# A change to a kernel

A Trainium2 kernel in raw Bass. Each change is traced through the code before it is run; then its result is given, and at the end why.

## The inputs

From the reference program:

~~~python
D_MODEL = 1024
BATCH = 1
SEQ = 512
DEPTH = 1
GRID_W = 64
MEM_LEN = 256
HEAD_DIM = 64
N_Q_HEADS = D_MODEL // HEAD_DIM
N_KV_HEADS = 4
GQA_GROUP = N_Q_HEADS // N_KV_HEADS
Q_WIDTH = N_Q_HEADS * HEAD_DIM
KV_WIDTH = N_KV_HEADS * HEAD_DIM
N_FOURIER_GROUPS = 4
FOURIER_GROUP_DIM = 128
FOURIER_WIDTH = N_FOURIER_GROUPS * FOURIER_GROUP_DIM
IN_WIDTH = Q_WIDTH + 2 * KV_WIDTH + FOURIER_WIDTH + 2 * D_MODEL
ROPE_AXIS_DIM = HEAD_DIM // 2
ROPE_THETA = 10000.0
Q_BLOCK = 128
N_CROSS_HEADS = 4
CROSS_HEAD_DIM = 64
CROSS_WIDTH = N_CROSS_HEADS * CROSS_HEAD_DIM
D_FF = 2816
RMS_EPS = 1e-6
kernel_name = "hybrid_fnet_axial_gqa_macaron_encoder"
_drawn_inputs = setup_inputs
def setup_inputs(seed: int = 0) -> dict:
    key = jax.random.key(seed)
    ks = iter(jax.random.split(key, 32))
    f32 = jnp.float32
    def dense(shape):
        return jax.random.normal(next(ks), (DEPTH,) + shape, f32) * (shape[0] ** -0.5)
    def gain(shape):
        return 1.0 + 0.1 * jax.random.normal(next(ks), shape, f32)
    return {
        "x": jax.random.normal(next(ks), (BATCH, SEQ, D_MODEL), f32),
        "mem": jax.random.normal(next(ks), (BATCH, MEM_LEN, D_MODEL), f32),
        "g_ffn1": gain((DEPTH, D_MODEL)),
        "w1_gate": dense((D_MODEL, D_FF)),
        "w1_up": dense((D_MODEL, D_FF)),
        "w1_down": dense((D_FF, D_MODEL)),
        "g_mix": gain((DEPTH, D_MODEL)),
        "w_in": dense((D_MODEL, IN_WIDTH)),
        "q_gain": gain((DEPTH, HEAD_DIM)),
        "k_gain": gain((DEPTH, HEAD_DIM)),
        "w_fourier_branch": dense((FOURIER_WIDTH, D_MODEL)),
        "w_attn_branch": dense((Q_WIDTH, D_MODEL)),
        "w_out": dense((D_MODEL, D_MODEL)),
        "g_cross": gain((DEPTH, D_MODEL)),
        "g_mem": gain((DEPTH, D_MODEL)),
        "w_cq": dense((D_MODEL, CROSS_WIDTH)),
        "w_ck": dense((D_MODEL, CROSS_WIDTH)),
        "w_cv": dense((D_MODEL, CROSS_WIDTH)),
        "w_co": dense((CROSS_WIDTH, D_MODEL)),
        "g_ffn2": gain((DEPTH, D_MODEL)),
        "w2_gate": dense((D_MODEL, D_FF)),
        "w2_up": dense((D_MODEL, D_FF)),
        "w2_down": dense((D_FF, D_MODEL)),
        "g_final": gain((D_MODEL,)),
    }
def setup_inputs(seed=0):
    import zlib
    import numpy as np
    out = dict(_drawn_inputs(seed))
    spreads = {}
    factors = {'q_gain': 8.0, 'k_gain': 8.0, 'g_cross': 5.5, 'g_mem': 3.931, 'g_ffn2': 5.153}
    for name, (base, spread) in spreads.items():
        noise = np.random.default_rng([zlib.crc32(name.encode()), seed]).standard_normal(out[name].shape)
        drawn = base * np.exp(spread * noise) if base else spread * noise
        out[name] = __import__('jax').numpy.asarray(drawn.astype(out[name].dtype))
    for name, factor in factors.items():
        out[name] = (out[name] * factor).astype(out[name].dtype)
    return out
~~~

## The kernel

This version passes the check below. Parts that the changes do not touch are left out, as marked.

~~~python
from contextlib import ExitStack
import numpy as np
import concourse.bass as bass
from concourse import mybir
ACT = mybir.ActivationFunctionType
ALU = mybir.AluOpType
AX = mybir.AxisListType
F32 = mybir.dt.float32
F32R = mybir.dt.float32r
P = 128
TOKENS = 512
D_MODEL = 1024
D_TILES = D_MODEL // P
MEM_LEN = 256
HEAD_DIM = 64
N_HEADS = 16
N_KV = 4
N_CROSS = 4
# ... lines 19 to 21 left out
PAIRS = D_TILES // 2
GROUPS = 4
EPS = 1e-6
# ... lines 25 to 27 left out
CHUNK = D_TILES * COLS
# ... lines 29 to 33 left out
C_IN = C_DOWN1 + 4 * PAIRS
# ... lines 35 to 43 left out
def encoder_block(nc, xT, memT, stream, gains, head_gains, rope, channel_dft, identity, outT):
    with ExitStack() as ctx:
        base = -(-nc.sbuf_base // 32) * 32
        def at(name, shape, kib, dt=F32):
            return nc.alloc_sbuf_tensor_at(name, shape, dt, offset=base + int(kib * KIB))
# ... lines 49 to 58 left out
        SM = 68
# ... lines 60 to 64 left out
        head_gain = at("head_gain", [P, 8], SM + 2.75)
        ch_raw = at("ch_raw", [P, 2 * P], SM + 3)
        ch_hi = at("ch_hi", [P, 2 * P], SM + 4, F32R)
        ch_lo = at("ch_lo", [P, 2 * P], SM + 5, F32R)
        row_max = at("row_max", [P, 2, 4], SM + 6)
        T = SM + 6.25
        newton = at("newton", [P, TOKENS], T + 2)
        neg_half = at("neg_half", [P, TOKENS], T + 4)
# ... lines 73 to 76 left out
        up_t = at("up_t", [P, 2, TOKENS], T + 8)
        V = T + 12
        x_hi = at("x_hi", [P, D_TILES, TOKENS], V, F32R)
        x_lo = at("x_lo", [P, D_TILES, TOKENS], V + 16, F32R)
        ff_hi = at("ff_hi", [P, FF_TILES, TOKENS], V + 32, F32R)
        ff_lo = at("ff_lo", [P, FF_TILES, TOKENS], V + 76, F32R)
        kq = at("kq", [P, 10, TOKENS], V + 32)
        v_t = at("v_t", [P, 2, TOKENS], V + 52)
# ... lines 85 to 91 stand in the diff
        hsq_hi = at("hsq_hi", [P, 2, TOKENS], V + 104, F32R)
        hsq_lo = at("hsq_lo", [P, 2, TOKENS], V + 108, F32R)
        hneg_half = at("hneg_half", [P, 2, TOKENS], V + 112)
        hrsq = at("hrsq", [P, 2, TOKENS], V + 116)
# ... lines 96 to 122 stand in the diff
            v_shape = [P, keys // P, 3 * HEAD_DIM]
            v_kib = keys // P * 0.75
# ... lines 125 to 141 stand in the diff
        final_t = at("final_t", [P, D_TILES, TOKENS], V)
        ps_a, ps_b, ps_c, ps_d = (psum(f"ps_{c}") for c in "abcd")
        stat = ps_d[:, 1, :]
        x_loaded = [sem(f"x_loaded{i}") for i in range(PAIRS)]
        gains_loaded = sem("gains_loaded")
        consts_loaded = sem("consts_loaded")
        rope_loaded = sem("rope_loaded")
        mem_loaded = sem("mem_loaded")
        first_half = {step: sem(f"first_half_{step}") for step in ("loaded", "hi", "lo")}
        stored = sem("stored")
        consts_set = sem("consts_set")
        ch_hi_made, ch_lo_made = sem("ch_hi_made"), sem("ch_lo_made")
# ... lines 154 to 156 left out
        chunk_used = sem("chunk_used")
        FREE = 1
        def sems(tag, *steps):
            return {step: sem(f"{tag}_{step}") for step in steps}
        norm_sems = sems("norm", "h_new0", "h_new1", "tile0", "x_hi", "squared", "x_lo", "summed", "stat",
# ... lines 162 to 164 left out
        class Norm:
            def __init__(self, earlier, earlier_updates, earlier_tile0):
                self.before = {step: norm_adds.get(step, 1) * earlier for step in norm_sems}
# ... lines 168 to 171 left out
            def at(self, step, value):
                return norm_sems[step], value + self.before[step]
        norms = {"ffn1": Norm(0, 0, 0), "mix": Norm(1, 0, 0), "cross": Norm(2, 1, 1), "ffn2": Norm(3, 2, 2),
# ... lines 175 to 177 left out
        pr = sems("proj", "out", "v_turned", "v_tok", "y_full", "y_hi", "f_hi", "f_lo", "a_full",
                  "a_hi", "a_lo")
        hd = sems("head", "sq", "sq_hi", "sq_lo", "stat", "neg_half", "root", "y_sq", "t_mul", "factor",
                  "scaled", "shuffled", "mul", "roped")
        mm = sems("mem", "squared", "sum", "stat", "neg_half", "root", "newton", "factor", "normed", "hi", "lo")
# ... lines 183 to 191 left out
        def convert_hi(act, b, q, cols=CHUNK, first=False):
            act.wait_ge(raw_loaded[b], 16 * q + 16)
            if not first:
                act.wait_ge(chunk_used, 2 * q + b - 1)
            nc.scalar.activation(w_hi[b][:, 0:cols], raw[b][:, 0:cols], ACT.Copy).then_inc(w_hi_made, 1)
        def convert_lo(dve, b, q, cols=CHUNK):
            dve.wait_ge(w_hi_made, 2 * q + b + 1)
            nc.vector.tensor_tensor(w_lo[b][:, 0:cols], raw[b][:, 0:cols],
                                    w_hi[b][:, 0:cols].bitcast(F32), ALU.subtract).then_inc(w_lo_made, 1)
# ... lines 201 to 210 left out
        pipes = (ps_a, ps_b)
        y_pipes = (ps_c, ps_d, ps_a, ps_b)
        dft_pipes = (ps_c, ps_b)
        co_banks = [ps[:, m, :] for ps in (ps_a, ps_b, ps_c, ps_d) for m in range(2)]
        class Attention:
# ... lines 216 to 220 left out
                self.s = sems(tag, "consts", "k_hi", "k_all", "v_hi", "v_all", "q_hi", "q_hi2", "q_lo", "s_full",
                              "row_max", "diag", "shift", "shift_in", "st_full", "p", "p_hi0", "p_hi1", "p_lo", "pv",
                              "log_denom", "inv_denom", "o")
            def kv(self, i):
                return self.buffers[i // self.per_kv % len(self.buffers)]
            def half(self, i):
                return slice(HEAD_DIM * (i % 2), HEAD_DIM * (i % 2) + HEAD_DIM)
        main = Attention("main", N_HEADS, TOKENS, kq[:, 2:10, :], kq[:, 2:10, :], kq[:, 0:2, :], v_tok[:, :, :],
                         kv_main, N_HEADS // N_KV, p_main)
        cross = Attention("crossatt", N_CROSS, MEM_LEN, cross_q[:, :, :], cross_o[:, :, :], cross_k[:, :, :],
                          cross_v[:, :, :], kv_cross, 1, p_cross)
        LOW, HIGH = slice(0, HEAD_DIM), slice(HEAD_DIM, P)
# ... lines 233 to 240 left out
        def _(sp):
# ... lines 242 to 255 left out
            half = CHUNK // 2
            sp.dma_start(raw[0][:, 0:half], stream[0, :, 0:half]).then_inc(first_half["loaded"], 16)
            for p in range(PAIRS):
                sp.dma_start(h[:, 2 * p:2 * p + 2, :], xT[:, 2 * p:2 * p + 2, :]).then_inc(x_loaded[p], 16)
                if p == 1:
                    sp.dma_start(raw[0][:, half:], stream[0, :, half:]).then_inc(raw_loaded[0], 16)
# ... lines 262 to 269 left out
            sp.wait_ge(chunk_used, C_BRANCH + 4 * (PAIRS - 1) + 1)
            sp.dma_start(mem[:, :, :], memT).then_inc(mem_loaded, 16)
# ... lines 272 to 275 left out
            for ready, first_tile, end in ((out_ready, 0, 2), (out_ready, 2, 4), (pool_out, DVE_TILES, 7),
                                           (out_ready, 4, DVE_TILES), (pool_out, 7, D_TILES)):
                sp.wait_ge(ready, end - (DVE_TILES if ready is pool_out else 0))
                sp.dma_start(outT[:, first_tile:end, :], final_t[:, first_tile:end, :]).then_inc(stored, 16)
# ... lines 280 to 294 stand in the diff
                    .then_inc(hd["mul"], 1)
                nc.gpsimd.tensor_tensor(rotated[:, :, :], normed[:, :, :], wide(rope_cos[:, :]), ALU.mult)\
                    .then_inc(hd["mul"], 1)
# ... lines 298 to 307 stand in the diff
                for i in range(at_.heads):
                    for j in range(at_.pairs):
                        two = slice(2 * j, 2 * j + 2)
                        pool.wait_ge(at_.s[f"p_hi{j}"], i + 1)
                        minus(p_lo[i % 2][:, two, :], at_.p_raw[:, two, :], p_hi[i % 2][:, two, :])\
                            .then_inc(at_.s["p_lo"], 1)
                    g = i // 4 + 1
                    if at_ is main and g < N_KV and i % 4 in (0, 2):
                        k1, k2, v1, v2 = at_.buffers[g % 2]
                        pool.wait_ge(at_.s["p_lo"], 2 * i + 2)
                        if i % 4 == 0:
                            pool.wait_ge(at_.s["k_hi"], 3 * (g + 1))
                            minus(k1[HIGH, :], at_.k_tiles[at_.half(g), g // 2, :], k1[at_.half(g), :])\
                                .then_inc(at_.s["k_all"], 1)
                            pool.wait_ge(at_.s["k_all"], g + 1)
                        else:
                            pool.wait_ge(at_.s["v_hi"], 2 * (g + 1))
                            values = at_.v_rows[:, :, HEAD_DIM * g:HEAD_DIM * (g + 1)]
# ... lines 326 to 335 stand in the diff
                pool.wait_ge(*n.at("squared", d + 1))
                pool.wait_ge(*n.at("summed", d + 1))
                nc.gpsimd.tensor_tensor(square_sum[:, :], square_sum[:, :], squares[d % 2][:, :], ALU.add)\
                    .then_inc(n["summed"], 1)
            pool.wait_ge(*norms["final"].at("factor", 1))
            pool.wait_ge(gained, D_TILES - DVE_TILES)
            for d in range(DVE_TILES, D_TILES):
                nc.gpsimd.tensor_tensor(final_t[:, d, :], final_t[:, d, :], row_factor[:, :], ALU.mult)\
                    .then_inc(pool_out, 1)
        @block.scalar
        def _(act):
            def copy(out, in_, scale=1.0):
                return nc.scalar.activation(out, in_, ACT.Copy, scale=scale)
            def high(n, gain_row, d, ready):
                act.wait_ge(*ready)
                copy(x_hi[:, d, :], h[:, d, :], gain[:, gain_row, d:d + 1]).then_inc(n["x_hi"], 1)
            def square(n, d, m, ready):
                act.wait_ge(*ready)
                act.wait_ge(*n.at("summed", d))
                nc.scalar.activation(squares[m][:, :], h[:, d, :], ACT.Square).then_inc(n["squared"], 1)
# ... lines 356 to 359 left out
            def inverse_root(out, neg_half_mean):
                return nc.scalar.activation(out, neg_half_mean, ACT.Abs_reciprocal_sqrt, scale=-2.0)
            def root(n, then=None):
                act.preload_act_table(ACT.Abs_reciprocal_sqrt)
                act.wait_ge(*n.at("neg_half", 1))
                inverse_root(rsq[:, :], neg_half[:, :]).then_inc(n["root"], 1)
                if then is not None:
                    act.preload_act_table(then)
# ... lines 368 to 392 left out
            act.dma_start(head_gain[:, :], head_gains).then_inc(consts_loaded, 16)
            act.dma_start(ident[:, :], identity).then_inc(consts_loaded, 16)
            act.dma_start(ch_raw[:, :], channel_dft).then_inc(consts_loaded, 16)
# ... lines 396 to 398 left out
            for d in range(D_TILES):
                if d == 0:
                    act.wait_ge(first_half["loaded"], 16)
                    copy(w_hi[0][:, 0:CHUNK // 2], raw[0][:, 0:CHUNK // 2]).then_inc(first_half["hi"], 1)
                if d == 4:
                    act.wait_ge(raw_loaded[0], 16)
                    copy(w_hi[0][:, CHUNK // 2:], raw[0][:, CHUNK // 2:]).then_inc(w_hi_made, 1)
                high(n, 0, d, (x_loaded[d // 2], 16))
            for d in range(D_TILES):
                if d == 0:
# ... lines 409 to 457 stand in the diff
                if g >= len(at_.buffers):
                    act.wait_ge(at_.s["st_full"], at_.pairs * at_.per_kv * (g - 1))
                copy(k1[LOW, :], source).then_inc(at_.s["k_hi"], 1)
                copy(k1[HIGH, :], source).then_inc(at_.s["k_hi"], 1)
                copy(k2[LOW, :], source).then_inc(at_.s["k_hi"], 1)
            def v_high(at_, g):
                k1, k2, v1, v2 = at_.buffers[g % len(at_.buffers)]
                values = at_.v_rows[:, :, HEAD_DIM * g:HEAD_DIM * (g + 1)]
                if g >= len(at_.buffers):
                    act.wait_ge(at_.s["pv"], at_.per_kv * (g - 1))
                copy(v1[:, :, LOW], values).then_inc(at_.s["v_hi"], 1)
                copy(v1[:, :, 2 * HEAD_DIM:], values).then_inc(at_.s["v_hi"], 1)
            def q_high(at_, i):
                source = at_.q_tiles[at_.half(i), i // 2, :]
                if i >= 4:
                    act.wait_ge(at_.s["st_full"], at_.pairs * (i - 3))
                copy(q1[i % 4][LOW, :], source).then_inc(at_.s["q_hi"], 1)
            def shift_in(at_, i):
                act.wait_ge(at_.s["shift"], i + 1)
                copy(q2[i % 4][HIGH, :], shift_bank[HIGH, :]).then_inc(at_.s["shift_in"], 1)
# ... lines 478 to 485 left out
            def second_high(at_, i):
                if at_.pairs == 2:
# ... lines 488 to 490 left out
                    copy(p_hi[i % 2][:, 2:4, :], at_.p_raw[:, 2:4, :]).then_inc(at_.s["p_hi1"], 1)
            def invert(at_, i):
                e = at_.half(i)
                act.wait_ge(at_.s["pv"], i + 1)
# ... lines 495 to 500 stand in the diff
                        invert(at_, i - 2)
                    exponentials(at_, i)
                    if i + 1 < at_.heads:
                        shift_in(at_, i + 1)
                    second_high(at_, i)
                    if i + 3 < at_.heads:
                        q_high(at_, i + 3)
# ... lines 508 to 512 left out
                    if at_ is main and i == N_HEADS - 3:
                        convert_hi(act, 1, C_BRANCH // 2)
                for i in (at_.heads - 2, at_.heads - 1):
                    before[i]()
                    invert(at_, i)
            act.preload_act_table_set("natural_log_exp_and_others")
            for tt in range(4):
# ... lines 520 to 533 stand in the diff
            def split_x(tiles):
                act.wait_ge(main.s["pv"], N_HEADS - (tiles[0] == 0))
                for k in tiles:
                    copy(x_hi[:, k, :], h[:, k, :], gain[:, 1, k:k + 1]).then_inc(br["x_hi"], 1)
            attention(main, {N_HEADS - 2: lambda: None, N_HEADS - 1: lambda: split_x(range(4))})
            split_x(range(4, D_TILES))
            convert_hi(act, 0, C_BRANCH // 2 + 1)
            act.preload_act_table(ACT.Sigmoid)
            act.wait_ge(main.s["o"], N_HEADS)
            for half in range(2):
                s = slice(4 * half, 4 * half + 4)
                copy(o_hi[:, s, :], main.out_tiles[:, s, :]).then_inc(br["o_hi"], 1)
            def branch(m, last):
                q = C_BRANCH // 2 + 2 * m
                act.wait_ge(br["gf_out"], m + 1 + FREE)
                nc.scalar.activation(gf_t[:, :, :], gf_t[:, :, :], ACT.Sigmoid).then_inc(br["sig_f"], 1)
                convert_hi(act, 1, q + 1)
                act.wait_ge(br["ga_out"], m + 1 + FREE)
                nc.scalar.activation(ga_t[:, :, :], ga_t[:, :, :], ACT.Sigmoid).then_inc(br["sig_a"], 1)
                convert_hi(act, 0, q + 2, CHUNK if last else BRANCH_K[0] * COLS)
                if last:
                    act.wait_ge(mem_loaded, 16)
                    nc.scalar.activation(mem_sq[:, :, :], mem[:, :, :], ACT.Square).then_inc(mm["squared"], 1)
# ... lines 557 to 559 left out
                copy(m_hi[:, bass.ds(2 * m, 2), :], merged_t[:, :, :]).then_inc(br["m_hi"], 1)
# ... lines 561 to 608 left out
        def _(dve):
            def tt(out, a, b, op):
                return nc.vector.tensor_tensor(out, a, b, op)
            def minus(out, a, hi):
                return tt(out, a, hi.bitcast(F32), ALU.subtract)
# ... lines 614 to 641 left out
            def factor(n):
                dve.wait_ge(*n.at("stat", 1))
                half_mean(neg_half[:, :], stat, D_MODEL).then_inc(n["neg_half"], 1)
                dve.wait_ge(*n.at("neg_half", 1))
                refine(row_factor[:, :], rsq[:, :], neg_half[:, :], newton[:, :], n["root"], n["newton"],
                       n["factor"], n.before["root"])
            rf = wide(row_factor[:, :])
# ... lines 649 to 663 left out
            def down(n, gain_row, c0, p, last, end):
# ... lines 665 to 669 left out
                dve.wait_ge(chunk_used, c0 + 4 * p + 4)
# ... lines 671 to 689 left out
            half = CHUNK // 2
            for d in range(D_TILES):
                if d == 0:
                    dve.wait_ge(first_half["hi"], 1)
                    minus(w_lo[0][:, 0:half], raw[0][:, 0:half], w_hi[0][:, 0:half]).then_inc(first_half["lo"], 1)
                if d == 4:
                    dve.wait_ge(w_hi_made, 1)
                    minus(w_lo[0][:, half:], raw[0][:, half:], w_hi[0][:, half:]).then_inc(w_lo_made, 1)
                low(n, 0, d)
            for d in range(D_TILES):
                if d == 0:
# ... lines 701 to 762 stand in the diff
                dve.wait_ge(at_.s["k_hi"], 3 * (g + 1))
                minus(k1[HIGH, :], at_.k_tiles[e, g // 2, :], k1[e, :]).then_inc(at_.s["k_all"], 1)
            def v_low(at_, g):
                k1, k2, v1, v2 = at_.buffers[g % len(at_.buffers)]
                dve.wait_ge(at_.s["v_hi"], 2 * (g + 1))
                values = at_.v_rows[:, :, HEAD_DIM * g:HEAD_DIM * (g + 1)]
                minus(v2[:, :, LOW], values, v1[:, :, LOW]).then_inc(at_.s["v_all"], 1)
                minus(v2[:, :, 2 * HEAD_DIM:], values, v1[:, :, LOW]).then_inc(at_.s["v_all"], 1)
            def q_high(at_, i):
                if i >= 4:
                    dve.wait_ge(at_.s["st_full"], at_.pairs * (i - 3))
                nc.vector.tensor_copy(q1[i % 4][HIGH, :], at_.q_tiles[at_.half(i), i // 2, :])\
                    .then_inc(at_.s["q_hi2"], 1)
            def q_low(at_, i):
                dve.wait_ge(at_.s["q_hi"], i + 1)
                dve.wait_ge(at_.s["q_hi2"], i + 1)
                e = at_.half(i)
                minus(q2[i % 4][LOW, :], at_.q_tiles[e, i // 2, :], q1[i % 4][e, :]).then_inc(at_.s["q_lo"], 1)
            def row_maxima(at_, i, j):
                tiles, bank = score_tiles(at_, j)
                dve.wait_ge(at_.s["s_full"], at_.steps * i + j + 1)
                nc.vector.tensor_reduce(row_max[:, i % 2, tiles[0]:tiles[-1] + 1], bank, AX.X, ALU.max)\
                    .then_inc(at_.s["row_max"], 1)
            def diagonal(at_, i):
                dve.wait_ge(at_.s["row_max"], at_.steps * (i + 1))
                if i >= 1:
                    dve.wait_ge(at_.s["shift"], i)
                nc.vector.scalar_tensor_tensor(diag[:, :, :], wide(ident[:, :], 4), -1.0,
                                               row_max[:, i % 2, :].unsqueeze(2).to_broadcast([P, 4, P]),
                                               ALU.mult, ALU.mult).then_inc(at_.s["diag"], 1)
            def probabilities(at_, i):
                if i >= 2:
                    dve.wait_ge(at_.s["pv"], i - 1)
                dve.wait_ge(at_.s["p"], at_.pairs * i + 1)
                nc.vector.tensor_copy(p_hi[i % 2][:, 0:2, :], at_.p_raw[:, 0:2, :]).then_inc(at_.s["p_hi0"], 1)
            def normalize(at_, i):
# ... lines 799 to 804 stand in the diff
                    if later:
                        row_maxima(at_, i + 2, 0)
                    if i >= 2:
                        normalize(at_, i - 2)
                    probabilities(at_, i)
                    if later and at_.steps == 2:
                        row_maxima(at_, i + 2, 1)
                    if i + 3 < at_.heads:
                        q_high(at_, i + 3)
                    if later:
                        diagonal(at_, i + 2)
                    if i + 3 < at_.heads:
                        q_low(at_, i + 3)
                    if at_ is main and i == N_HEADS - 3:
                        convert_lo(dve, 1, C_BRANCH // 2)
                    if at_ is cross and i == 1:
                        convert_lo(dve, 1, C_CK // 2 + 1)
# ... lines 822 to 842 stand in the diff
                s = slice(2 * half, 2 * half + 2)
                minus(a_lo[:, s, :], dft_pipes[half][:, :, :], a_hi[:, s, :]).then_inc(pr["a_lo"], 1)
            def split_x(tiles):
                for k in tiles:
                    dve.wait_ge(br["x_hi"], k + 1)
                    nc.vector.scalar_tensor_tensor(x_lo[:, k, :], h[:, k, :], gain[:, 1, k:k + 1],
                                                   x_hi[:, k, :].bitcast(F32), ALU.mult, ALU.subtract)\
# ... lines 850 to 853 left out
            for half in range(2):
                s = slice(4 * half, 4 * half + 4)
                dve.wait_ge(br["o_hi"], half + 1)
                minus(o_lo[:, s, :], main.out_tiles[:, s, :], o_hi[:, s, :]).then_inc(br["o_lo"], 1)
            def branch(m, last):
                q = C_BRANCH // 2 + 2 * m
                dve.wait_ge(chunk_used, 2 * q + 2)
                tt(gf_t[:, :, :], ps_b[:, :, :], rf, ALU.mult).then_inc(br["gf_out"], 1)
                convert_lo(dve, 1, q + 1)
                dve.wait_ge(br["sig_f"], m + 1)
                tt(gf_t[:, :, :], ps_a[:, :, :], gf_t[:, :, :], ALU.mult).then_inc(br["yf"], 1)
                dve.wait_ge(chunk_used, 2 * q + 3)
                tt(ga_t[:, :, :], ps_d[:, :, :], rf, ALU.mult).then_inc(br["ga_out"], 1)
# ... lines 867 to 870 left out
                dve.wait_ge(chunk_used, 2 * q + 4)
                tt(ga_t[:, :, :], ps_c[:, :, :], ga_t[:, :, :], ALU.mult).then_inc(br["ya"], 1)
                dve.wait_ge(br["yf"], m + 1 + FREE)
                dve.wait_ge(br["ya"], m + 1 + FREE)
                tt(merged_t[:, :, :], gf_t[:, :, :], ga_t[:, :, :], ALU.add).then_inc(br["merged"], 1)
# ... lines 876 to 955 left out
        def _(pe):
            def sum_rows(n):
                pe.wait_ge(*n.at("summed", D_TILES + 1))
                nc.tensor.matmul(stat, ones[:, :], square_sum[:, :], start=True, stop=True).then_inc(n["stat"], 1)
# ... lines 960 to 1036 left out
            def scores(at_, i, j):
                k1, k2, v1, v2 = at_.kv(i)
                if j == 0:
                    pe.wait_ge(at_.s["k_all"], i // at_.per_kv + 1)
                    pe.wait_ge(at_.s["q_hi"], i + 1)
                    pe.wait_ge(at_.s["q_hi2"], i + 1)
                if at_.steps * i + j >= 1:
                    pe.wait_ge(at_.s["row_max"], at_.steps * i + j)
                tiles, bank = score_tiles(at_, j)
                for t, qt in enumerate(tiles):
                    last = nc.tensor.matmul(bank[:, t, :], q1[i % 4][:, qt * P:(qt + 1) * P], k1[:, :],
                                            start=True, stop=True)
                last.then_inc(at_.s["s_full"], 1)
            def shift(at_, i):
                pe.wait_ge(at_.s["diag"], i + 1)
                if i >= 1:
                    pe.wait_ge(at_.s["shift_in"], i)
                nc.tensor.matmul(shift_bank, pick[:, :], diag[:, :, :], start=True, stop=True)\
                    .then_inc(at_.s["shift"], 1)
            def turned_scores(at_, i):
                k1, k2, v1, v2 = at_.kv(i)
# ... lines 1058 to 1070 left out
            def values(at_, i, j):
                k1, k2, v1, v2 = at_.kv(i)
# ... lines 1073 to 1083 left out
            def attention(at_, before_last):
                pe.wait_ge(at_.s["consts"], 4 * len(at_.buffers))
# ... lines 1086 to 1100 left out
            pe.wait_ge(ch_lo_made, 1)
            pe.wait_ge(hd["neg_half"], 5 + FREE)
            for g0 in (0, 2):
                pe.wait_ge(pr["f_lo"], g0 // 2 + 1)
                for tt_ in range(4):
                    if y_pipes[tt_] is ps_b:
                        pe.wait_ge(pr["out"], 8)
                    for g in (g0, g0 + 1):
                        last = product(y_pipes[tt_][:, g // 2, (g % 2) * COLS:(g % 2 + 1) * COLS],
                                       part((f_hi, f_lo), g, slice(tt_ * P, (tt_ + 1) * P)), (ch_hi[:, :], ch_lo[:, :]),
# ... lines 1111 to 1121 stand in the diff
                    for tt_ in range(4):
                        if i == 0:
                            pe.wait_ge(pr["out"], 9 + tt_ if g < 2 else 12)
                        s = slice(tt_ * TOKENS, (tt_ + 1) * TOKENS)
                        last = product(dft_pipes[g // 2][:, g % 2, :],
                                       part((y_hi, y_lo), tt_, slice(g * COLS + i * P, g * COLS + (i + 1) * P)),
                                       (w_hi[i][:, s], w_lo[i][:, s]), i == 0 and tt_ == 0, i == 1 and tt_ == 3)
                    if g == GROUPS - 1 and i == 0:
                        last.then_inc(chunk_used, 1)
                    if i == 1 and g % 2 == 1:
                        last.then_inc(pr["a_full"], 1)
                    if (i, g) in between:
                        between[i, g]()
            pe.drain().then_inc(chunk_used, 1)
            def first_fourier_branch():
                pe.wait_ge(main.s["row_max"], 2 * N_HEADS)
                fourier_branch(C_BRANCH)
            def fourier_branch(c):
# ... lines 1140 to 1143 left out
                last.then_inc(chunk_used, 1)
            attention(main, first_fourier_branch)
            def branch(m, last_turn):
                c = C_BRANCH + 4 * m
                pe.wait_ge(w_lo_made, c + 2)
                pe.wait_ge(br["gf_out"], m + FREE)
# ... lines 1150 to 1153 left out
                last.then_inc(chunk_used, 1)
# ... lines 1155 to 1306 left out
~~~

## The check

Each version is built for the chip and then run in the instruction-level simulator with its race detector on. The run must end, and the outputs must be finite and agree with the reference within bounds. A version can fail by a data race, a semaphore race, a deadlock, NaN or inf, wrong values, a read of memory that it has not written, or a refusal by the build. The simulator fills memory that was never written with NaN and refuses most reads of bytes that still belong to an earlier tile.

## Change 1, to the kernel above

~~~diff
--- before.py
+++ after.py
@@ -85,7 +85,7 @@
         f_t = at("f_t", [P, GROUPS, TOKENS], V + 56)
         f_lo = at("f_lo", [P, GROUPS, TOKENS], V + 56, F32R)
         f_hi = at("f_hi", [P, GROUPS, TOKENS], V + 64, F32R)
-        v_tok = at("v_tok", [P, 4, N_KV * HEAD_DIM], V + 88)
+        v_tok = at("v_tok", [P, 4, N_KV * HEAD_DIM], V + 82)
         rope_cos = at("rope_cos", [P, TOKENS], V + 96)
         rope_sin = at("rope_sin", [P, TOKENS], V + 98)
         hsq = at("hsq", [P, 2, TOKENS], V + 100)
@@ -96,27 +96,27 @@
         hnewton = at("hnewton", [P, 2, TOKENS], T)
         shuffled = at("shuffled", [P, 2, TOKENS], T + 4)
         rotated = at("rotated", [P, 2, TOKENS], T + 8)
-        normed = at("normed", [P, 2, TOKENS], V + 92)
-        mem = at("mem", [P, D_TILES, MEM_LEN], V + 72)
-        mem_sq = at("mem_sq", [P, D_TILES, MEM_LEN], V + 80)
-        mem_hi = at("mem_hi", [P, D_TILES, MEM_LEN], V + 56, F32R)
-        mem_lo = at("mem_lo", [P, D_TILES, MEM_LEN], V + 64, F32R)
-        msum = at("msum", [P, MEM_LEN], V + 48)
-        mneg_half = at("mneg_half", [P, MEM_LEN], V + 49)
-        mrsq = at("mrsq", [P, MEM_LEN], V + 50)
-        mnewton = at("mnewton", [P, MEM_LEN], V + 51)
-        cross_k = at("cross_k", [P, 2, MEM_LEN], V + 88)
-        cross_v = at("cross_v", [P, 2, MEM_LEN], V + 90)
+        normed = at("normed", [P, 2, TOKENS], V + 86)
+        mem = at("mem", [P, D_TILES, MEM_LEN], V + 96)
+        mem_sq = at("mem_sq", [P, D_TILES, MEM_LEN], V + 64)
+        mem_hi = at("mem_hi", [P, D_TILES, MEM_LEN], V + 72, F32R)
+        mem_lo = at("mem_lo", [P, D_TILES, MEM_LEN], V + 80, F32R)
+        msum = at("msum", [P, MEM_LEN], V + 92)
+        mneg_half = at("mneg_half", [P, MEM_LEN], V + 93)
+        mrsq = at("mrsq", [P, MEM_LEN], V + 94)
+        mnewton = at("mnewton", [P, MEM_LEN], V + 95)
+        cross_k = at("cross_k", [P, 2, MEM_LEN], V + 60)
+        cross_v = at("cross_v", [P, 2, MEM_LEN], V + 62)
         y_hi = at("y_hi", [P, 4, 2 * TOKENS], V, F32R)
         y_lo = at("y_lo", [P, 4, 2 * TOKENS], V + 16, F32R)
-        a_hi = at("a_hi", [P, GROUPS, TOKENS], V + 72, F32R)
-        a_lo = at("a_lo", [P, GROUPS, TOKENS], V + 80, F32R)
+        a_hi = at("a_hi", [P, GROUPS, TOKENS], V + 96, F32R)
+        a_lo = at("a_lo", [P, GROUPS, TOKENS], V + 64, F32R)
         p_hi = [at(f"p_hi{b}", [P, 4, TOKENS], V + 8 * b, F32R) for b in range(2)]
         p_lo = [at(f"p_lo{b}", [P, 4, TOKENS], V + 16 + 8 * b, F32R) for b in range(2)]
         p_main = at("p_main", [P, 4, TOKENS], V + 56)
         p_cross = at("p_cross", [P, 2, TOKENS], V + 72)
-        diag = at("diag", [P, 4, P], T + 6, F32R)
-        q_at = (V + 52, V + 92, V + 116, T)
+        diag = at("diag", [P, 4, P], V + 94, F32R)
+        q_at = (V + 52, V + 90, V + 116, T)
         q1 = [at(f"q1_{b}", [P, TOKENS], q_at[b], F32R) for b in range(4)]
         q2 = [at(f"q2_{b}", [P, TOKENS], q_at[b] + 2, F32R) for b in range(4)]
         def kv_buffer(tag, kib, keys):
@@ -125,17 +125,17 @@
             return (at(f"k1_{tag}", [P, keys], kib, F32R), at(f"k2_{tag}", [P, keys], kib + keys / 256, F32R),
                     at(f"v_hi_{tag}", v_shape, kib + keys / 128, F32R),
                     at(f"v_lo_{tag}", v_shape, kib + keys / 128 + v_kib, F32R))
-        kv_main = [kv_buffer(f"m{b}", V + 96 + 10 * b, TOKENS) for b in range(2)]
+        kv_main = [kv_buffer(f"m{b}", V + 72 + 32 * b, TOKENS) for b in range(2)]
         kv_cross = [kv_buffer(f"c{b}", V + 96 + 5 * b, MEM_LEN) for b in range(N_CROSS)]
         denom = at("denom", [P, TOKENS], T + 4)
         cross_q = at("cross_q", [P, 2, TOKENS], V + 32)
         cross_o = at("cross_o", [P, 2, TOKENS], V + 36)
         co_hi = at("co_hi", [P, 2, TOKENS], V + 80, F32R)
         co_lo = at("co_lo", [P, 2, TOKENS], V + 84, F32R)
-        o_hi = at("o_hi", [P, D_TILES, TOKENS], V + 56, F32R)
-        o_lo = at("o_lo", [P, D_TILES, TOKENS], V + 88, F32R)
+        o_hi = at("o_hi", [P, D_TILES, TOKENS], V + 72, F32R)
+        o_lo = at("o_lo", [P, D_TILES, TOKENS], V + 104, F32R)
         m_hi = at("m_hi", [P, D_TILES, TOKENS], V + 32, F32R)
-        m_lo = at("m_lo", [P, D_TILES, TOKENS], V + 104, F32R)
+        m_lo = at("m_lo", [P, D_TILES, TOKENS], V + 48, F32R)
         gf_t = at("gf_t", [P, 2, TOKENS], T)
         ga_t = at("ga_t", [P, 2, TOKENS], T + 4)
         merged_t = at("merged_t", [P, 2, TOKENS], T + 8)
@@ -280,15 +280,20 @@
             sp.wait_ge(stored, 5 * 16)
         @block.gpsimd
         def _(pool):
-            def fill_all(semaphore, fills):
+            def fill_all(semaphore, fills, before=0):
                 for n, (out, value) in enumerate(fills):
-                    if n:
-                        pool.wait_ge(semaphore, n)
+                    if before + n:
+                        pool.wait_ge(semaphore, before + n)
                     nc.gpsimd.memset(out.bitcast(F32), value).then_inc(semaphore, 1)
             fill_all(consts_set, [(head_ones[:, :], 0.0), (pick[:, :], 0.0),
                                   (ones[:, :], 1.0), (head_ones[LOW, LOW], 1.0), (head_ones[HIGH, HIGH], 1.0),
                                   (pick[:, 64:96], 1.0)])
+            def constants(at_, buffers, before=0):
+                fill_all(at_.s["consts"], [fill for k1, k2, v1, v2 in buffers for fill in (
+                    (k2[HIGH, :], 0.0), (k2[64:65, :], 1.0),
+                    (v1[:, :, HIGH], 1.0), (v2[:, :, HIGH], 0.0))], before)
             pool.wait_ge(rope_loaded, 32)
+            constants(main, kv_main[:1])
             with pool.Fori(0, 5) as s:
                 pool.wait_ge(hd["shuffled"], s + 1)
                 nc.gpsimd.tensor_tensor(shuffled[:, :, :], shuffled[:, :, :], wide(rope_sin[:, :]), ALU.mult)\
@@ -298,10 +303,6 @@
                 wait_apart(pool, hd["mul"], 2 * s + 2)
                 nc.gpsimd.tensor_tensor(kq[:, bass.ds(2 * s, 2), :], shuffled[:, :, :], rotated[:, :, :], ALU.add)\
                     .then_inc(hd["roped"], 1)
-            def constants(at_):
-                fill_all(at_.s["consts"], [fill for k1, k2, v1, v2 in at_.buffers for fill in (
-                    (k2[HIGH, :], 0.0), (k2[64:65, :], 1.0),
-                    (v1[:, :, HIGH], 1.0), (v2[:, :, HIGH], 0.0))])
             def minus(out, a, hi):
                 return nc.gpsimd.tensor_tensor(out, a, hi.bitcast(F32), ALU.subtract)
             def low_parts(at_):
@@ -326,10 +327,11 @@
                             minus(v2[:, :, LOW], values, v1[:, :, LOW]).then_inc(at_.s["v_all"], 1)
                             minus(v2[:, :, 2 * HEAD_DIM:], values, v1[:, :, LOW]).then_inc(at_.s["v_all"], 1)
             pool.wait_ge(hd["roped"], 5)
-            constants(main)
+            constants(main, kv_main[1:], 4)
             low_parts(main)
             pool.wait_ge(chunk_used, C_OUT + PAIRS)
-            constants(cross)
+            pool.wait_ge(mm["lo"], D_TILES)
+            constants(cross, kv_cross)
             low_parts(cross)
             n = norms["ffn2"]
             for d in range(D_TILES):
@@ -409,49 +411,6 @@
                     convert_hi(act, 1, 0, first=True)
                 square(n, d, d % 2, (x_loaded[d // 2], 16))
             ffn("ffn1", "mix", C_FFN1, 1, False)
-            act.wait_ge(chunk_used, C_IN)
-            act.dma_start(rope_cos[:, :], rope[0]).then_inc(rope_loaded, 16)
-            act.dma_start(rope_sin[:, :], rope[1]).then_inc(rope_loaded, 16)
-            root(norms["mix"])
-            def square_heads(s):
-                act.wait_ge(pr["out"], s + 1 if s == 0 else s + 2)
-                if s >= 1:
-                    act.wait_ge(hd["stat"], s)
-                nc.scalar.activation(hsq[:, :, :], kq[:, 2 * s:2 * s + 2, :], ACT.Square).then_inc(hd["sq"], 1)
-                act.wait_ge(hd["sq"], s + 1)
-                copy(hsq_hi[:, :, :], hsq[:, :, :]).then_inc(hd["sq_hi"], 1)
-            def head_root(s):
-                act.wait_ge(hd["stat"], s + 1)
-                if s >= 1:
-                    act.wait_ge(hd["t_mul"], s)
-                nc.scalar.activation(hneg_half[:, :, :], ps_c[:, :, :], ACT.Copy, bias=-0.5 * EPS,
-                                     scale=-0.5 / HEAD_DIM).then_inc(hd["neg_half"], 1)
-                act.wait_ge(hd["neg_half"], s + 1 + FREE)
-                if s >= 1:
-                    act.wait_ge(hd["scaled"], s)
-                inverse_root(hrsq[:, :, :], hneg_half[:, :, :]).then_inc(hd["root"], 1)
-                act.wait_ge(hd["root"], s + 1)
-                nc.scalar.activation(hnewton[:, :, :], hrsq[:, :, :], ACT.Square).then_inc(hd["y_sq"], 1)
-            q0 = C_IN // 2
-            act.wait_ge(consts_loaded, 48)
-            copy(ch_hi[:, :], ch_raw[:, :]).then_inc(ch_hi_made, 1)
-            convert_hi(act, 0, q0 + 1)
-            square_heads(0)
-            convert_hi(act, 1, q0 + 1)
-            for u in range(2, 6):
-                convert_hi(act, u % 2, q0 + u // 2 + 1)
-                square_heads(u - 1)
-                if u == 2:
-                    act.wait_ge(pr["v_turned"], 1)
-                    copy(v_tok[:, :, :].rearrange("p a b -> p (a b)"),
-                         ps_d[:, :, :].rearrange("p a b -> p (a b)")).then_inc(pr["v_tok"], 1)
-                head_root(u - 2)
-            convert_hi(act, 0, q0 + 4)
-            act.wait_ge(pr["out"], 7)
-            copy(f_hi[:, 0:2, :], f_t[:, 0:2, :]).then_inc(pr["f_hi"], 1)
-            head_root(4)
-            act.wait_ge(pr["out"], 8)
-            copy(f_hi[:, 2:4, :], f_t[:, 2:4, :]).then_inc(pr["f_hi"], 1)
             def k_high(at_, g):
                 k1, k2, v1, v2 = at_.buffers[g % len(at_.buffers)]
                 source = at_.k_tiles[at_.half(g), g // 2, :]
@@ -495,6 +454,54 @@
                 nc.scalar.activation(denom[e, :], pv_bank[at_.half(i + 1), :], ACT.Ln).then_inc(at_.s["log_denom"], 1)
                 act.wait_ge(at_.s["log_denom"], i + 1)
                 nc.scalar.activation(denom[e, :], denom[e, :], ACT.Exp, scale=-1.0).then_inc(at_.s["inv_denom"], 1)
+            act.wait_ge(chunk_used, C_IN)
+            act.dma_start(rope_cos[:, :], rope[0]).then_inc(rope_loaded, 16)
+            act.dma_start(rope_sin[:, :], rope[1]).then_inc(rope_loaded, 16)
+            root(norms["mix"])
+            def square_heads(s):
+                act.wait_ge(pr["out"], s + 1 if s == 0 else s + 2)
+                if s >= 1:
+                    act.wait_ge(hd["stat"], s)
+                nc.scalar.activation(hsq[:, :, :], kq[:, 2 * s:2 * s + 2, :], ACT.Square).then_inc(hd["sq"], 1)
+                act.wait_ge(hd["sq"], s + 1)
+                copy(hsq_hi[:, :, :], hsq[:, :, :]).then_inc(hd["sq_hi"], 1)
+            def head_root(s):
+                act.wait_ge(hd["stat"], s + 1)
+                if s >= 1:
+                    act.wait_ge(hd["t_mul"], s)
+                nc.scalar.activation(hneg_half[:, :, :], ps_c[:, :, :], ACT.Copy, bias=-0.5 * EPS,
+                                     scale=-0.5 / HEAD_DIM).then_inc(hd["neg_half"], 1)
+                act.wait_ge(hd["neg_half"], s + 1 + FREE)
+                if s >= 1:
+                    act.wait_ge(hd["scaled"], s)
+                inverse_root(hrsq[:, :, :], hneg_half[:, :, :]).then_inc(hd["root"], 1)
+                act.wait_ge(hd["root"], s + 1)
+                nc.scalar.activation(hnewton[:, :, :], hrsq[:, :, :], ACT.Square).then_inc(hd["y_sq"], 1)
+            q0 = C_IN // 2
+            act.wait_ge(consts_loaded, 48)
+            copy(ch_hi[:, :], ch_raw[:, :]).then_inc(ch_hi_made, 1)
+            convert_hi(act, 0, q0 + 1)
+            square_heads(0)
+            convert_hi(act, 1, q0 + 1)
+            for u in range(2, 6):
+                convert_hi(act, u % 2, q0 + u // 2 + 1)
+                square_heads(u - 1)
+                if u == 2:
+                    act.wait_ge(pr["v_turned"], 1)
+                    copy(v_tok[:, :, :].rearrange("p a b -> p (a b)"),
+                         ps_d[:, :, :].rearrange("p a b -> p (a b)")).then_inc(pr["v_tok"], 1)
+                head_root(u - 2)
+            convert_hi(act, 0, q0 + 4)
+            act.wait_ge(pr["out"], 7)
+            copy(f_hi[:, 0:2, :], f_t[:, 0:2, :]).then_inc(pr["f_hi"], 1)
+            head_root(4)
+            act.wait_ge(hd["roped"], 2)
+            k_high(main, 0)
+            q_high(main, 0)
+            q_high(main, 1)
+            v_high(main, 0)
+            act.wait_ge(pr["out"], 8)
+            copy(f_hi[:, 2:4, :], f_t[:, 2:4, :]).then_inc(pr["f_hi"], 1)
             def attention(at_, before):
                 for i in range(at_.heads):
                     if i >= 2:
@@ -520,14 +527,10 @@
                 act.wait_ge(pr["y_full"], tt + 1)
                 copy(y_hi[:, tt, :], y_pipes[tt].rearrange("p a b -> p (a b)")).then_inc(pr["y_hi"], 1)
             convert_hi(act, 1, q0 + 4)
+            shift_in(main, 0)
             act.wait_ge(hd["roped"], 5)
-            k_high(main, 0)
-            for i in range(3):
-                q_high(main, i)
-            act.wait_ge(pr["v_tok"], 1)
-            v_high(main, 0)
+            q_high(main, 2)
             convert_hi(act, 0, C_BRANCH // 2, BRANCH_K[0] * COLS)
-            shift_in(main, 0)
             for half in range(2):
                 act.wait_ge(pr["a_full"], half + 1)
                 copy(a_hi[:, 2 * half:2 * half + 2, :], dft_pipes[half][:, :, :]).then_inc(pr["a_hi"], 1)
@@ -701,62 +704,6 @@
                     convert_lo(dve, 1, 0)
                 add_squares(n, d, d % 2)
             ffn("ffn1", "mix", C_FFN1, 1, False)
-            q0 = C_IN // 2
-            dve.wait_ge(consts_loaded, 48)
-            factor(norms["mix"])
-            def project_out(u, b, out):
-                dve.wait_ge(chunk_used, C_IN + u + 1)
-                tt(out, pipes[b][:, :, :], rf, ALU.mult).then_inc(pr["out"], 1)
-            def square_low(s):
-                dve.wait_ge(hd["sq_hi"], s + 1)
-                minus(hsq_lo[:, :, :], hsq[:, :, :], hsq_hi[:, :, :]).then_inc(hd["sq_lo"], 1)
-            def y_low(tt_):
-                dve.wait_ge(pr["y_hi"], tt_ + 1)
-                minus(y_lo[:, tt_, :], y_pipes[tt_].rearrange("p a b -> p (a b)"), y_hi[:, tt_, :])\
-                    .then_inc(pr["out"], 1)
-            def f_low(half):
-                s = slice(2 * half, 2 * half + 2)
-                dve.wait_ge(pr["f_hi"], half + 1)
-                minus(f_lo[:, s, :], f_t[:, s, :], f_hi[:, s, :]).then_inc(pr["f_lo"], 1)
-            def norm_heads(s):
-                if s == 4:
-                    f_low(0)
-                    project_out(7, 1, f_t[:, 2:4, :])
-                dve.wait_ge(hd["neg_half"], s + 1 + FREE)
-                dve.wait_ge(hd["y_sq"], s + 1)
-                tt(hnewton[:, :, :], hnewton[:, :, :], hneg_half[:, :, :], ALU.mult).then_inc(hd["t_mul"], 1)
-                if s == 4:
-                    f_low(1)
-                    for tt_ in range(4):
-                        y_low(tt_)
-                dve.wait_ge(hd["t_mul"], s + 1)
-                nc.vector.scalar_tensor_tensor(hrsq[:, :, :], hnewton[:, :, :], 1.5, hrsq[:, :, :],
-                                               ALU.add, ALU.mult).then_inc(hd["factor"], 1)
-                dve.wait_ge(hd["factor"], s + 1)
-                if s >= 1:
-                    dve.wait_ge(hd["mul"], 2 * s)
-                nc.vector.scalar_tensor_tensor(normed[:, :, :], kq[:, 2 * s:2 * s + 2, :], head_gain[:, s:s + 1],
-                                               hrsq[:, :, :], ALU.mult, ALU.mult).then_inc(hd["scaled"], 1)
-                if s >= 1:
-                    dve.wait_ge(hd["roped"], s)
-                dve.wait_ge(hd["scaled"], s + 1)
-                nc.vector.stream_shuffle(shuffled[:, :, :], normed[:, :, :], [(i + 16) % 32 for i in range(32)])\
-                    .then_inc(hd["shuffled"], 1)
-            project_out(0, 0, kq[:, 0:2, :])
-            convert_lo(dve, 0, q0 + 1)
-            square_low(0)
-            dve.wait_ge(ch_hi_made, 1)
-            minus(ch_lo[:, :], ch_raw[:, :], ch_hi[:, :]).then_inc(ch_lo_made, 1)
-            project_out(1, 1, v_t[:, :, :])
-            convert_lo(dve, 1, q0 + 1)
-            for u in range(2, 6):
-                project_out(u, u % 2, kq[:, 2 * u - 2:2 * u, :])
-                convert_lo(dve, u % 2, q0 + u // 2 + 1)
-                square_low(u - 1)
-                norm_heads(u - 2)
-            project_out(6, 0, f_t[:, 0:2, :])
-            convert_lo(dve, 0, q0 + 4)
-            norm_heads(4)
             def k_low(at_, g):
                 k1, k2, v1, v2 = at_.buffers[g % len(at_.buffers)]
                 e = at_.half(g)
@@ -799,6 +746,72 @@
                 e = at_.half(i)
                 dve.wait_ge(at_.s["inv_denom"], i + 1)
                 tt(at_.out_tiles[e, i // 2, :], pv_bank[e, :], denom[e, :], ALU.mult).then_inc(at_.s["o"], 1)
+            q0 = C_IN // 2
+            dve.wait_ge(consts_loaded, 48)
+            factor(norms["mix"])
+            def project_out(u, b, out):
+                dve.wait_ge(chunk_used, C_IN + u + 1)
+                tt(out, pipes[b][:, :, :], rf, ALU.mult).then_inc(pr["out"], 1)
+            def square_low(s):
+                dve.wait_ge(hd["sq_hi"], s + 1)
+                minus(hsq_lo[:, :, :], hsq[:, :, :], hsq_hi[:, :, :]).then_inc(hd["sq_lo"], 1)
+            def y_low(tt_):
+                dve.wait_ge(pr["y_hi"], tt_ + 1)
+                minus(y_lo[:, tt_, :], y_pipes[tt_].rearrange("p a b -> p (a b)"), y_hi[:, tt_, :])\
+                    .then_inc(pr["out"], 1)
+            def f_low(half):
+                s = slice(2 * half, 2 * half + 2)
+                dve.wait_ge(pr["f_hi"], half + 1)
+                minus(f_lo[:, s, :], f_t[:, s, :], f_hi[:, s, :]).then_inc(pr["f_lo"], 1)
+            def norm_heads(s):
+                if s == 4:
+                    f_low(0)
+                    project_out(7, 1, f_t[:, 2:4, :])
+                    k_low(main, 0)
+                    q_high(main, 0)
+                dve.wait_ge(hd["neg_half"], s + 1 + FREE)
+                dve.wait_ge(hd["y_sq"], s + 1)
+                tt(hnewton[:, :, :], hnewton[:, :, :], hneg_half[:, :, :], ALU.mult).then_inc(hd["t_mul"], 1)
+                if s == 4:
+                    f_low(1)
+                    q_low(main, 0)
+                    for tt_ in range(4):
+                        y_low(tt_)
+                    q_high(main, 1)
+                    row_maxima(main, 0, 0)
+                dve.wait_ge(hd["t_mul"], s + 1)
+                nc.vector.scalar_tensor_tensor(hrsq[:, :, :], hnewton[:, :, :], 1.5, hrsq[:, :, :],
+                                               ALU.add, ALU.mult).then_inc(hd["factor"], 1)
+                if s == 4:
+                    row_maxima(main, 0, 1)
+                    diagonal(main, 0)
+                    convert_lo(dve, 1, q0 + 4)
+                    q_low(main, 1)
+                dve.wait_ge(hd["factor"], s + 1)
+                if s >= 1:
+                    dve.wait_ge(hd["mul"], 2 * s)
+                nc.vector.scalar_tensor_tensor(normed[:, :, :], kq[:, 2 * s:2 * s + 2, :], head_gain[:, s:s + 1],
+                                               hrsq[:, :, :], ALU.mult, ALU.mult).then_inc(hd["scaled"], 1)
+                if s >= 1:
+                    dve.wait_ge(hd["roped"], s)
+                dve.wait_ge(hd["scaled"], s + 1)
+                nc.vector.stream_shuffle(shuffled[:, :, :], normed[:, :, :], [(i + 16) % 32 for i in range(32)])\
+                    .then_inc(hd["shuffled"], 1)
+            project_out(0, 0, kq[:, 0:2, :])
+            convert_lo(dve, 0, q0 + 1)
+            square_low(0)
+            dve.wait_ge(ch_hi_made, 1)
+            minus(ch_lo[:, :], ch_raw[:, :], ch_hi[:, :]).then_inc(ch_lo_made, 1)
+            project_out(1, 1, v_t[:, :, :])
+            convert_lo(dve, 1, q0 + 1)
+            for u in range(2, 6):
+                project_out(u, u % 2, kq[:, 2 * u - 2:2 * u, :])
+                convert_lo(dve, u % 2, q0 + u // 2 + 1)
+                square_low(u - 1)
+                norm_heads(u - 2)
+            project_out(6, 0, f_t[:, 0:2, :])
+            convert_lo(dve, 0, q0 + 4)
+            norm_heads(4)
             def attention(at_, before):
                 for i in range(at_.heads):
                     later = i + 2 < at_.heads
@@ -822,21 +835,12 @@
                 for i in (at_.heads - 2, at_.heads - 1):
                     before[i]()
                     normalize(at_, i)
-            convert_lo(dve, 1, q0 + 4)
-            k_low(main, 0)
-            q_high(main, 0)
-            q_low(main, 0)
-            row_maxima(main, 0, 0)
-            row_maxima(main, 0, 1)
-            diagonal(main, 0)
-            q_high(main, 1)
-            q_low(main, 1)
             row_maxima(main, 1, 0)
+            v_low(main, 0)
+            row_maxima(main, 1, 1)
+            diagonal(main, 1)
             q_high(main, 2)
             q_low(main, 2)
-            row_maxima(main, 1, 1)
-            diagonal(main, 1)
-            v_low(main, 0)
             convert_lo(dve, 0, C_BRANCH // 2, BRANCH_K[0] * COLS)
             for half in range(2):
                 dve.wait_ge(pr["a_hi"], half + 1)
@@ -1111,11 +1115,11 @@
                                        True, True)
                     if g0 == 2:
                         last.then_inc(pr["y_full"], 1)
-            between = {(0, 3): lambda: scores(main, 0, 0),
-                       (1, 0): lambda: scores(main, 0, 1),
-                       (1, 1): lambda: shift(main, 0),
-                       (1, 2): lambda: scores(main, 1, 0),
-                       (1, 3): lambda: scores(main, 1, 1)}
+            between = {(0, 0): lambda: scores(main, 0, 0),
+                       (0, 1): lambda: scores(main, 0, 1),
+                       (0, 3): lambda: shift(main, 0),
+                       (1, 0): lambda: scores(main, 1, 0),
+                       (1, 2): lambda: scores(main, 1, 1)}
             for i in range(2):
                 pe.wait_ge(w_lo_made, C_DFT + i + 1)
                 for g in range(GROUPS):
~~~

### Trace

1. The hunks in order.
   - Layout A: `v_tok` to V+82, `normed` V+86, `mem` V+96, `mem_sq` V+64, `mem_hi` V+72, `mem_lo` V+80, the four mem statistics V+92..96, `cross_k`/`cross_v` V+60..64, `a_hi` V+96, `a_lo` V+64, `diag` V+94, `q_at[1]` V+90.
   - Layout B: `kv_main` V+72..82 and V+104..114, `o_hi` V+72..88, `o_lo` V+104..120, `m_lo` V+48..64.
   - Pool: `fill_all` gets `before`. Buffer 0 is filled before the rope loop, buffer 1 after `roped` 5. The cross fills also wait on `mm["lo"]`.
   - Activation: helper functions move above the projection. `k_high(0)`, `q_high(0)`, `q_high(1)`, `v_high(0)` run after `head_root(4)`, and `shift_in(0)` runs before `roped` 5. The wait on `pr["v_tok"]` is gone.
   - Vector: the first head's work moves into `norm_heads(4)`. Three blocks that followed are reordered.
   - TensorE: the `between` slots move earlier.

2. Early fill of buffer 0. Bytes: k1 72..74, k2 74..76, v1 76..79, v2 79..82. The former owners are `ff_hi` (32..76) and `ff_lo` (76..120). Pool waits `rope_loaded` 32, and those DMAs are issued after `act.wait_ge(chunk_used, C_IN)`, when the down projection has read both. The fill is ordered. In the second call `before=4`, so its first memset waits consts >= 4 and the count ends at 8. TensorE asks `4 * len(at_.buffers)` = 8. Early `scores` read only k1 and q1, which hold no constants.

3. Fill of buffer 1, k2 106..108, v1 108..111, v2 111..114, over `hsq_hi`, `hsq_lo`, `hneg_half`. `roped` 5 follows `shuffled` 5, `scaled` 5, `factor` 5, `t_mul` 5 and `stat` 5. The last TensorE read and the last Vector read are therefore over. Closed by `pool.wait_ge(hd["roped"], 5)`.

4. The tight span during projection: buffer 0 72..82, `v_tok` 82..86, `normed` 86..90, q buffer 1 90..94, `diag` 94..96, rope 96..100, `hsq` 100..104. These are disjoint. `q1[0]`/`q2[0]` at 52..56 lie on `v_t`. Activation waited `pr["v_turned"]` at u == 2, before its q copies. Vector's `q_high(main, 0)` follows `k_low`, whose `k_hi` >= 3 comes from Activation after that wait. TensorE's transposes of `v_t` are done for both.

5. Does `v_high(0)` read `v_tok` too early with its wait removed? The writer is Activation's own copy at u == 2. Afterwards Activation executes `head_root(0)` and waits `hd["neg_half"]`, an increment by a later Activation instruction. It also waits `roped` 2, which descends from `y_sq`, later still. The Trainium skill gives ScalarE as a strict FIFO, and it asks for a semaphore on a same-engine dependence. These waits are completions of later instructions on that queue, so the copy is behind them. Closed.

6. Are the sources roped? Iteration s writes `kq` 2s and 2s+1. `act.wait_ge(hd["roped"], 2)` gives tiles 0..3: k of group 0 and heads 0..3. Vector in `norm_heads(3)` already waited `roped` 3. Later heads need up to `roped` 5 on Vector. `q_low(main, 2)` waits `q_hi` 3, which Activation issues after `roped` 5, so `q_high(3)` onward is ordered.

7. q buffer 2 (116..120) lies on `hrsq`. Activation writes it after `roped` 5. Vector writes it after its own `scaled` 5, which it waited on before the shuffle, and after `y_sq` 5. Buffer 3 at T lies on `hnewton` and is first written inside attention. Both close.

8. Deadlock walk.
   - Vector enters `norm_heads(4)` with `convert_lo(dve, 0, q0 + 4)` done. `f_low(0)` needs f_hi 1. `project_out(7)` makes out = 8. `k_low` needs `k_hi` 3, after `head_root(4)`, which needs t_mul 4 and scaled 4 from the previous trip.
   - `f_low(1)` needs f_hi 2: Activation reaches it after out 8. TensorE then forms y, Activation copies four tiles, and `y_low` gives out 9..12.
   - TensorE (0,0) waits 9, 10, 11, 12 for tt_ 0..3, then `scores(0,0)` with k_all 1, q_hi 1, q_hi2 1. `row_maxima(0,0)` gives row_max 1. After (0,1), `scores(0,1)` gives s_full 2, then row_max 2 and diag 1. After (0,3), `shift(0)` waits diag 1.
   - Trip i == 1 waits `C_DFT + 2`, which is `convert_lo(dve, 1, q0 + 4)`. It now sits after `diagonal(main, 0)`, and nothing before it needs i == 1. Its w_hi comes from `convert_hi(act, 1, q0 + 4)`, placed before `shift_in(main, 0)`. No cycle.

9. The rest: (1,0) runs `scores(1,0)` with q_hi 2, q_hi2 2, row_max 2. Vector finishes head norm 4 with mul 8 and roped 4, then `row_maxima(1,0)` gives 3, which `scores(1,1)` at (1,2) needs. `diagonal(1)` needs row_max 4 and shift 1. Activation passes `shift_in(0)`, and Pool produces roped 5 from shuffled 5. All are met.

10. PSUM. Could `scores(0,0)` after (0,0) overwrite y data in its banks? The g == 0 loop already waited out 12, so every y pipe is read by both engines. `dft_pipes` are ps_c and ps_b; the score and shift banks are defined in left-out lines. The relative order scores 0, scores 0, shift, scores 1, scores 1 is unchanged. The old slots ran with accumulations open or not yet read in both DFT pipes, so the attention banks must be outside them. The new slots run with no more accumulations open than the old slot (0,3) did.

11. `a_hi` 96..104 on rope and `hsq`: Activation has waited roped 5. `a_lo` 64..72 on `f_hi`: it follows a_full, after the y products. Both survive until `fourier_branch` of m = 3: `o_hi` stops at 88, `o_lo` starts at 104, `m_lo` stops at 64, `p_main` stops at 64.

12. `mem` on `a_hi` and `mem_sq` on `a_lo`: the DMA waits `C_BRANCH + 4 * (PAIRS - 1) + 1`, the last Fourier branch chunk. `mem_hi`/`mem_lo` cover exactly `o_hi`, as the old pair covered the old `o_hi`. The statistics at 92..96 lie on q2 of buffer 1 and `diag`, idle after `main.s["o"]` 16.

13. `o_hi` covers kv buffer 0, `v_tok` and part of `normed`; it is written after `o` 16, which follows every pv. `o_lo` covers buffer 1 and q buffer 2 and follows `o_hi`. `m_lo` 48..64 covers output tiles 6 and 7, q buffer 0 and `p_main`. It splits `merged_t`, made by Vector after its `o_lo` reads. Its write stands in left-out lines, behind merged.

14. `cross_k`/`cross_v` 60..64 lie on `m_lo` tiles 6 and 7. Are they written before the output projection ends? `convert_lo(dve, 1, C_CK // 2 + 1)` happens inside cross attention, so chunk C_CK + 3 is beyond C_OUT's four. The consecutive chunks C_CK onward thus follow C_OUT, and the projected k appears after `m_lo` was read.

15. `kv_cross` 96..116 now lies on `mem` 96..104. Constants wait `mm["lo"]` for D_TILES = 8, and `k_high(cross)` follows the projection that consumed mem_lo. The increments of `mm["lo"]` are left out. The gain is per tile, so one per tile is likely. Pool makes none of mem's parts, so the wait cannot block itself. `p_cross` 72..76 on `mem_hi` and `co_hi`/`co_lo` on `mem_lo` come later.

16. No fault was found. The riskiest new access is the early write of `q1[0]` on `v_t` together with `scores(0,0)` after (0,0). It closes by `act.wait_ge(pr["v_turned"], 1)` and by the out 12 wait of the g == 0 loop. What remains open is the count of `mm["lo"]` and the hidden bank map. The forecast is a pass.

Verdict before the run: it passes the check (chance of passing: 86 in 100).

### Result

The version passed the check.

## Why change 1 passed

A near version failed with a data race:

~~~text
RaceCondition: Single-core race (core 0)
WRITE(diag_117) without proper synchronization with prior op READ(shuffled_94) which is Pool instruction #30, but this WRITE is only synchronized with Pool instructions through #26.
Prior Instruction I-480 :  PL TensorTensor out=[dt.float32@kq_80_set:R[Pool_tmp_485][[5120, 128], [1, 1024]]] in=[dt.float32@shuffled_94_set:[[1024, 128], [1, 1024]], dt.float32@rotated_95_set:[[1024, 128], [1, 1024]]] op=AluOpType.add  update:S[head_roped]++1
[cut]
~~~

From that version to this one:

~~~diff
--- before.py
+++ after.py
@@ -116,6 +116,6 @@
         p_main = at("p_main", [P, 4, TOKENS], V + 56)
         p_cross = at("p_cross", [P, 2, TOKENS], V + 72)
-        diag = at("diag", [P, 4, P], T + 6, F32R)
-        q_at = (V + 52, V + 90, V + 114, T)
+        diag = at("diag", [P, 4, P], V + 94, F32R)
+        q_at = (V + 52, V + 90, V + 116, T)
         q1 = [at(f"q1_{b}", [P, TOKENS], q_at[b], F32R) for b in range(4)]
         q2 = [at(f"q2_{b}", [P, TOKENS], q_at[b] + 2, F32R) for b in range(4)]
@@ -127,5 +127,5 @@
                     at(f"v_lo_{tag}", v_shape, kib + keys / 128 + v_kib, F32R))
         kv_main = [kv_buffer(f"m{b}", V + 72 + 32 * b, TOKENS) for b in range(2)]
-        kv_cross = [kv_buffer(f"c{b}", V + 94 + 5 * b, MEM_LEN) for b in range(N_CROSS)]
+        kv_cross = [kv_buffer(f"c{b}", V + 96 + 5 * b, MEM_LEN) for b in range(N_CROSS)]
         denom = at("denom", [P, TOKENS], T + 4)
         cross_q = at("cross_q", [P, 2, TOKENS], V + 32)
~~~

The weakest place is `diagonal(main, 0)`, which now runs inside `norm_heads(4)`. It comes before that call's `dve.wait_ge(hd["roped"], s)` with s = 4, so Vector has waited only for `roped` 3. Pool's fourth add may still be reading `shuffled`, which occupies T+4 to T+8.

In the near version `diag` was at T+6 and 2 KiB long (4 × 128 × 4 bytes), inside `shuffled`. The message names this pair: WRITE(diag_117) against READ(shuffled_94) by the Pool add that increments `head_roped`, synchronized only through Pool #26, not #30. That #30 is the fourth add is likely, by the `roped` 3 wait. The fifth `stream_shuffle` would also write there, and no printed wait holds it back until `shift(main, 0)` has read `diag` (not run).

`diag = at("diag", [P, 4, P], V + 94, F32R)` removes the overlap. V+94 to V+96 lies between q buffer 1 (90 to 94) and `rope_cos` (96), and its former owner `ff_lo` is dead after `C_IN`. Before the change `diagonal(main, 0)` stood after `norm_heads(4)` and after `k_low(main, 0)`, whose `k_hi` 3 Activation made behind its `roped` 5 wait, so T+6 was free by then.

The rule comes from the message and code: an overlapping write needs a wait covering the other engine's last read.

On a chip. No chip run of this version is shown, and a pass in the simulator leaves that open.

The trace in hindsight. The forecast was right. Step 4 decided it: its layout puts `diag` at 94..96, disjoint from its neighbours. It never says that the old T+6 place lay in `shuffled`, or that the diagonal now precedes the `roped` 4 wait, so the main hazard is closed by layout alone and not named. Step 16 says "The riskiest new access is the early write of `q1[0]` on `v_t`"; the near run shows that the early write of `diag` was the riskier one. The other recounted addresses and semaphore values hold. Steps 10, 13, 14 and 15 rested partly on left-out lines: the bank map, the m_lo write, the chunk constants and the increments of `mm["lo"]`. The pass settles those doubts for the simulator only.

To carry over. When a change moves an instruction ahead of a cross-engine wait, list every buffer it writes and check by bytes that none overlaps a scratch tile whose reader that wait covered.
